# A change to a kernel

A Trainium2 kernel in Tile. Each change is traced through the code before it is run; then its result is given, and at the end why.

## The inputs

From the reference program:

~~~python
D_MODEL = 1024
BATCH = 1
SEQ = 512
DEPTH = 1
CHUNK = 64
Q_BLOCK = 128
N_MEM = 256
MIX_WIDTH = D_MODEL
FOX_WIDTH = MIX_WIDTH // 2
HGRN_WIDTH = MIX_WIDTH - FOX_WIDTH
FOX_HEAD_DIM = 64
FOX_HEADS = FOX_WIDTH // FOX_HEAD_DIM
HGRN_KEY_DIM = 128
HGRN_HEADS = HGRN_WIDTH // HGRN_KEY_DIM
HGRN_VAL_DIM = HGRN_WIDTH // HGRN_HEADS
X_HEADS = 4
X_HEAD_DIM = D_MODEL // X_HEADS
D_FF = 4 * D_MODEL
EPS = 1e-6
SPLITS = (FOX_WIDTH, FOX_WIDTH, FOX_WIDTH, FOX_HEADS, HGRN_WIDTH, HGRN_WIDTH, HGRN_WIDTH, HGRN_WIDTH)
IN_COLS = sum(SPLITS)
kernel_name = "hymba_fox_hgrn2_memory_block"
_drawn_inputs = setup_inputs
def setup_inputs(seed: int = 0) -> dict:
    key = jax.random.key(seed)
    ks = jax.random.split(key, 20)
    nrm = lambda k, shape, s: jax.random.normal(k, shape, jnp.float32) * s
    gain = lambda k, shape: 1.0 + 0.02 * jax.random.normal(k, shape, jnp.float32)
    return {
        "x": nrm(ks[0], (BATCH, SEQ, D_MODEL), 1.0),
        "mem": nrm(ks[1], (BATCH, N_MEM, D_MODEL), 1.0),
        "norm_mix_g": gain(ks[2], (DEPTH, D_MODEL)),
        "w_in": nrm(ks[3], (DEPTH, D_MODEL, IN_COLS), D_MODEL ** -0.5),
        "fox_f_bias": 1.0 + 0.1 * jax.random.normal(ks[4], (DEPTH, FOX_HEADS), jnp.float32),
        "hgrn_lb_logits": nrm(ks[5], (DEPTH + 1, HGRN_WIDTH), 0.1),
        "hgrn_norm_g": gain(ks[6], (DEPTH, HGRN_VAL_DIM)),
        "w_out": nrm(ks[7], (DEPTH, MIX_WIDTH, D_MODEL), MIX_WIDTH ** -0.5),
        "norm_x_g": gain(ks[8], (DEPTH, D_MODEL)),
        "norm_mem_g": gain(ks[9], (DEPTH, D_MODEL)),
        "w_xq": nrm(ks[10], (DEPTH, D_MODEL, D_MODEL), D_MODEL ** -0.5),
        "w_xkv": nrm(ks[11], (DEPTH, D_MODEL, 2 * D_MODEL), D_MODEL ** -0.5),
        "w_xo": nrm(ks[12], (DEPTH, D_MODEL, D_MODEL), D_MODEL ** -0.5),
        "norm_ff_g": gain(ks[13], (DEPTH, D_MODEL)),
        "w1": nrm(ks[14], (DEPTH, D_MODEL, D_FF), D_MODEL ** -0.5),
        "w2": nrm(ks[15], (DEPTH, D_FF, D_MODEL), D_FF ** -0.5),
        "final_norm_g": gain(ks[16], (D_MODEL,)),
    }
def setup_inputs(seed=0):
    import zlib
    import numpy as np
    out = dict(_drawn_inputs(seed))
    spreads = {}
    factors = {'norm_mix_g': 3.644,
     'fox_f_bias': 2.781,
     'hgrn_lb_logits': 8.0,
     'hgrn_norm_g': 6.769,
     'norm_x_g': 8.0,
     'norm_mem_g': 8.0,
     'norm_ff_g': 11.574,
     'final_norm_g': 8.212}
    for name, (base, spread) in spreads.items():
        noise = np.random.default_rng([zlib.crc32(name.encode()), seed]).standard_normal(out[name].shape)
        drawn = base * np.exp(spread * noise) if base else spread * noise
        out[name] = __import__('jax').numpy.asarray(drawn.astype(out[name].dtype))
    for name, factor in factors.items():
        out[name] = (out[name] * factor).astype(out[name].dtype)
    return out
~~~

## The kernel

This version passes the check below. Parts that the changes do not touch are left out, as marked.

~~~python
from collections import deque
from contextlib import ExitStack, nullcontext
import concourse.bass as bass
import concourse.tile as tile
from concourse import mybir
from concourse._compat import with_exitstack
from concourse.masks import make_identity
F32 = mybir.dt.float32
R = mybir.dt.float32r
U8 = mybir.dt.uint8
AF = mybir.ActivationFunctionType
ALU = mybir.AluOpType
# ... lines 13 to 15 left out
NT = S // P
D = 1024
KC = D // P
# ... lines 19 to 60 left out
):
    nc = tc.nc
    te, ve, ac, gp = nc.tensor, nc.vector, nc.scalar, nc.gpsimd
# ... lines 64 to 66 left out
    cp = ctx.enter_context(tc.tile_pool(name="cp", bufs=1))
# ... lines 68 to 70 left out
    ap_ = ctx.enter_context(tc.tile_pool(name="ap", bufs=4))
# ... lines 72 to 156 left out
    def behind(at, first, why):
        tc.add_manual_dep(at.ins, first.ins.name, order_only, reason=why)
    def split_behind(name, what, first):
        if (name, what) in at_split:
            behind(at_split[name, what], first, "split later")
        else:
            pinned[name, what] = first
    def split_made(name, what, at):
        at_split[name, what] = at
        if (name, what) in pinned:
            behind(at, pinned[name, what], "split later")
    def split_of(hi, lo, raw, name=None):
        def split(what="hl"):
            at = None
            if "h" in what:
                at = ac.activation(hi, raw, AF.Copy)
# ... lines 173 to 180 left out
        return split
# ... lines 182 to 219 left out
        stream.append(tuple([u[x] for u in units] for x in range(2)))
# ... lines 221 to 244 left out
        stream.append(tuple([u[x] for u in parts] for x in range(2)))
# ... lines 246 to 296 left out
    def next_panel():
        while len(stream) < len(specs) and sum(parts_of(i) for i in range(state["used"], len(stream) + 1)) <= 4:
            for split in load_next():
                with ahead(PW):
                    split()
# ... lines 302 to 309 left out
    def gemm_fm(ps, wt, col, ahi, alo, n=S, order=range(KC), begun=False, late=False):
# ... lines 311 to 320 left out
    def gemm_tm(ps, wt, ahi, alo, tb, nk=KC):
# ... lines 322 to 396 left out
    ac.activation(act0, zero[:, 0:1], AF.Identity)
    first = load_next((4, 2), more_x)
# ... lines 399 to 410 left out
    def rstd_of(ms, n, name, r=None, scale=1.0, eng=gp):
        e = sm(n, name + "e")
        eng.tensor_scalar(e, ms, scale, EPS, op0=ALU.mult, op1=ALU.add)
        if r is None:
            r = sm(n, name)
        gp.tensor_tensor(r, e, mhalf[:, 0:n], op=ALU.pow)
        return r
    def norm_rows(t, name):
# ... lines 419 to 423 left out
        r = rstd_of(ms[:, 0:1], 1, name + "r")
        ve.tensor_scalar(t, t, r, None, op0=ALU.mult)
# ... lines 426 to 443 left out
    park = ap_.tile([P, KC, S], F32, tag="act", name="park")
# ... lines 445 to 457 left out
        r, c = int(rc[0]), int(rc[1])
        n0 = g * HG + c * WT
        return w_xq[r * S : (r + 1) * S, n0 : n0 + WT].rearrange("(k p) n -> p k n", p=P)
    wsum = {}
    def sum_jobs(kind, g):
        block = {"u": block1, "d": block2, "q": block_q}[kind]
        shape = [P, 2, S] if kind == "d" else [P, UK, WT]
        for name in SUMS:
            wsum[kind, g, name] = drp.tile(shape, F32, name=f"ws{kind}{g}{name}")
        def first(name):
            dma = nc.sync.dma_start(wsum[kind, g, name], block(g, SUMS[name][0]))
            copied.add((kind, g, name))
            return dma
        def sums():
            for name, (_, b) in SUMS.items():
                while (kind, g, name) not in copied:
                    copies.popleft()()
                src = wsum[kind, g, b] if b in SUMS else block(g, b)
                more = {"max_dma_last_dim": 2048} if b in SUMS else {}
                yield gp.dma_start(wsum[kind, g, name], src, accum_op=ALU.add, **more)
        return [lambda name=name: first(name) for name in SUMS], sums()
    class Presum:
        def __init__(self):
            self.jobs, self.spent, self.next, self.at = deque(), 0.0, PACE[0][0], None
        def emit(self):
            while self.jobs:
                dma = next(self.jobs[0], None)
                if dma is None:
                    self.jobs.popleft()
                    continue
                sync = mybir.DependencyInfo(mybir.DependencyClass.Sync, mybir.DependencyReason.DATA)
                tc.add_manual_dep(dma.ins, self.at.ins.name, sync, reason="presum")
                if self.spent >= PACE[-1][0]:
                    tc.keep_in_program_order(dma)
                if len(self.jobs) > 1:
                    self.jobs[0], self.jobs[1] = self.jobs[1], self.jobs[0]
                return dma
        def tick(self, us, at):
            self.spent, self.at = self.spent + us, at
            while self.jobs and self.spent >= self.next:
                gap = next(gap for begin, gap in reversed(PACE) if self.next >= begin)
                if gap is None:
                    self.next = min(begin for begin, _ in PACE if begin > self.next)
                    continue
                self.emit()
                self.next += gap
            return us
    presum = Presum()
    sets = [sum_jobs("q", 1)]
    for g in range(DFF // HG):
        if g + 1 in SEVEN:
            sets.append(sum_jobs("u", g + 1))
        sets.append(sum_jobs("d", g))
    copies.extend(sets[0][0])
    for i in range(1, len(sets), 2):
        for some in zip(*(c for c, _ in sets[i : i + 2])):
            copies.extend(some)
    presum.jobs.extend(j for _, j in sets)
    ms0 = sm(NT, "ms0")
    gv = cp.tile([P, 33], F32, name="gv")
    lmx, lden = sm(4, "lmx"), sm(4, "lden")
    le = cp.tile([P, 2, 4], F32, name="le")
    lb, oml = cp.tile([P, 4], F32, name="lb"), cp.tile([P, 4], F32, name="oml")
    xps = {}
    def x_T(c):
        xps[c] = (tr, sc, pvt)[(0, 0, 1, 1, 2, 0, 0, 1)[c]](f"xn{c}")
        for tb in range(NT):
            te.transpose(xps[c][:, tb * P : (tb + 1) * P], xt[:, tb, c * P : (c + 1) * P], ident)
    def x_hi(c):
        ac.activation(hn_hi[:, c, :], xps[c], AF.Identity, scale=g_mix[:, c : c + 1])
    def x_lo(c):
        ve.scalar_tensor_tensor(hn_lo[:, c, :], xps[c], g_mix[:, c : c + 1], f(hn_hi[:, c, :]), op0=ALU.mult, op1=ALU.subtract)
    def x_park(c):
        part, dst = c // 2, park[:, c, :]
        if c % 2 == 0:
            ac.activation(dst, xps[c], AF.Copy)
        else:
            ve.tensor_copy(dst, xps[c])
        parked.add(c)
        if c ^ 1 in parked:
# ... lines 538 to 544 stand in the diff
    gmp = pvt("gmp")[:, 0:KC]
    te.transpose(gmp, gmr, ident[0:KC, 0:KC])
    g_mix = cp.tile([P, KC], F32, name="g_mix")
    with tc.manual_schedule(engines={mybir.EngineType.Activation, mybir.EngineType.DVE}):
        ve.tensor_copy(g_mix, gmp)
        x_T(0)
        for _ in range(WARM2):
            te.matmul(warm, one_w, one_x, start=True, stop=True)
        first[0]("vl")
        x_hi(0)
        x_lo(0)
        wt0 = stream[0]
        state["used"] = 1
        gfps = [mm(f"gf{i}") for i in range(2)]
        def rows_of(c, w, a, begin=False):
            for i in range(2):
                at = te.matmul(gfps[i], chunk(w, c, slice(i * P, (i + 1) * P)), a[:, c, :], start=begin, stop=False)
            return at
        rows_of(0, wt0[0], hn_hi, True)
        x_T(1)
        x_hi(1)
        first[1]("vl")
        x_lo(1)
# ... lines 568 to 574 stand in the diff
            gps.append(sc("gps", (P,)))
            te.transpose(gps[0], rows, ident)
        def l_soft():
            ve.tensor_copy(gv, gps[0][:, 0:33])
            ve.tensor_tensor(lmx, gv[:, 25:29], gv[:, 29:33], ALU.max)
            ve.tensor_tensor(le, gv[:, 25:33].rearrange("p (r k) -> p r k", r=2), lmx.unsqueeze(1).to_broadcast([P, 2, 4]), ALU.subtract)
            ac.activation(le, le, AF.Exp)
        def l_bounds():
            ve.tensor_tensor(lden, le[:, 0, :], le[:, 1, :], ALU.add)
            ve.reciprocal(lden, lden)
            ve.tensor_tensor(lb, le[:, 0, :], lden, ALU.mult)
            ve.tensor_scalar(oml, lb, -1.0, 1.0, op0=ALU.mult, op1=ALU.add)
        jobs = (
            (),
            (lambda: x_park(0), lambda: x_park(1)),
# ... lines 590 to 597 stand in the diff
            if c in (1, 2):
                rows_of(c, wt0[0], hn_hi)
                rows_of(c, wt0[1], hn_hi)
                at = rows_of(c, wt0[0], hn_lo)
                for _ in range(2):
                    presum.tick(3 * S / 2400, at)
            for g in gfg if c > 2 else ():
                next(g)
            if c + 2 < KC:
                x_T(c + 2)
                if c + 3 == KC:
                    rows_T()
                if c < 2:
                    first[c + 2]()
                x_hi(c + 2)
                x_lo(c + 2)
            for job in jobs[c]:
                job()
        for g in gfg:
            assert next(g, None) is None
        wt1 = stream[1]
        state["used"] = 2
        third = load_next()
        gfps.append(mm("gf2"))
        gf2 = gemm_fm(gfps[2], wt1, 0, hn_hi, hn_lo)
        for _ in range(GF):
            next(gf2)
        fb = cp.tile([P, FH], F32, name="fb")
        gp.tensor_copy(fb[:, 0:NT], r0)
        gp.dma_start(fb, fox_f_bias[0].partition_broadcast(P))
        pb = sc("rbc")
        for tb in range(NT):
# ... lines 630 to 636 stand in the diff
        Fg, Mv, Sa, Ag = [], [], [], []
        for hp in range(2):
            Fg.append(s4([2, S], f"F{hp}"))
            Mv.append(s4([2, S], f"mov{hp}"))
            Sa.append(s4([2, S], f"sta{hp}"))
        def kt_(h):
            return (Sa, Mv)[h % 2][h // 2][:, h % 2, :]
        def qt_(h):
            return (Mv, Sa)[h % 2][h // 2][:, h % 2, :]
        sg = [t2(f"sg{h}") for h in range(4)]
        def gate(h):
            ve.tensor_tensor(sg[h], gfps[h], rbc, ALU.mult)
            ac.activation(sg[h], sg[h], AF.Sigmoid)
        def forget(h):
            F_ = Fg[h // 2][:, h % 2, :]
            ac.activation(F_, sg[h], AF.Identity, scale=oml[:, h : h + 1], bias=lb[:, h : h + 1])
            ac.activation(kt_(h), F_, AF.Identity, scale=-1.0, bias=1.0)
# ... lines 654 to 659 stand in the diff
        third[0]()
        third[1]()
        run_now(gf3)
        gate(2)
        for h in range(3):
            forget(h)
    g_x, g_mem, g_ff, g_h = gv[:, 0:8], gv[:, 8:16], gv[:, 16:24], gv[:, 24:25]
    gate(3)
    forget(3)
    mx_hi = act_tile("mx_hi")
    nr0 = sm(NT, "nr0")
    ve.tensor_scalar(nr0, r0, -1.0, None, op0=ALU.mult)
    hsum, hdif = {}, {}
# ... lines 673 to 679 stand in the diff
        ve.tensor_tensor(hdif["5"], A2b, A2a, ALU.subtract)
        ve.tensor_tensor(hdif["6"], hdif["5"], A1a, ALU.add)
        ve.tensor_tensor(hdif["3"], hdif["6"], A1b, ALU.subtract)
        ve.tensor_tensor(hdif["7"], A1a, A2a, ALU.subtract)
    def token_parts():
        hs = [t.rearrange("p k (h n) -> p (k h) n", h=2) for t in (mx_hi, mx_lo)]
        for i, name in enumerate("5637"):
            hi, lo = hsum[name] = [t[:, 4 * i : 4 * i + 4, :] for t in hs]
            sign = -1.0 if name == "6" else 1.0
            ac.activation(hi, hdif[name], AF.Copy, scale=sign)
            ve.scalar_tensor_tensor(lo, hdif[name], sign, f(hi), op0=ALU.mult, op1=ALU.subtract)
        for name, ks, h in (("1", slice(0, 4), h1), ("2", slice(4, 8), h1), ("4", slice(4, 8), h2)):
            hsum[name] = hn_hi[:, ks, h], hn_lo[:, ks, h]
    for hp in range(2):
        wt = next_panel()
        if hp == 0:
            early_sum()
        if hp == 1:
            second_sum()
            token_sums()
            mx_lo = act_tile("mx_lo")
            token_parts()
        for j in range(2):
            h = 2 * hp + j
            ps = mm(f"gq{h}")
            run_now(gemm_fm(ps, wt, j * P, hn_hi, hn_lo))
            ve.tensor_tensor(qt_(h), ps, rbc, ALU.mult)
            at = ac.activation(qt_(h), qt_(h), AF.Silu)
    split_behind("5a", "h", at)
    def proj_tm(dst, n0, func, name):
        wt = next_panel()
        for tp in range(2):
            ps = mm(f"{name}{n0}{tp}", (2, WT))
            for j in range(2):
                yield from gemm_tm(ps[:, j, :], wt, hn_hi, hn_lo, 2 * tp + j)
            for j in range(2):
                tb = 2 * tp + j
                ac.activation(dst(tb, n0), ps[:, j, :], func, scale=r0[:, tb : tb + 1])
    def proj_wide(dsts, func, name):
        pss = [mm(f"{name}{tb}") for tb in range(NT - 1)] + [pvt(f"{name}3")]
        n = S // len(dsts)
        def done(tb, ps):
            for i, dst in enumerate(dsts):
                ac.activation(dst(tb), ps[:, i * n : (i + 1) * n], func, scale=r0[:, tb : tb + 1])
        yield from gemm_wide(pss, hn_hi, hn_lo, done)
    iv = [s4([2, S], f"iv{t}") for t in range(2)]
    gg = []
    fvt = []
    z = sm(32, "z")
    z3 = z.rearrange("p (t h) -> p t h", h=FH)
    def proj_ff():
        wt = next_panel()
        dst = new_fv()
        for tb in range(NT):
            ps = mm(f"gi0{tb}", (WT + FH,))
            yield from gemm_tm(ps, wt, hn_hi, hn_lo, tb)
            ac.activation(dst(tb), ps[:, 0:WT], AF.Identity, scale=r0[:, tb : tb + 1])
            ve.scalar_tensor_tensor(z3[:, tb, :], ps[:, WT : WT + FH], r0[:, tb : tb + 1], fb, op0=ALU.mult, op1=ALU.add)
    def new(lst, name):
        lst.extend((k4 if name == "gg" else s4)([2, S], f"{name}{t}") for t in range(2))
        return
        yield
    def new_fv():
        t = s4([NT, WT], f"fv{len(fvt)}")
        fvt.append(t)
        return lambda tb, n0=0: t[:, tb, :]
    U, W = [], []
    def seven(names):
        def tok(ts, tb):
            return ts[tb // 2][:, tb % 2, :]
        def done(name, t, ps):
            if name == "1":
                ac.activation(tok(iv, t), ps, AF.Identity, scale=r0[:, t : t + 1])
            elif name == "2":
                ve.scalar_tensor_tensor(tok(iv, t), ps, r0[:, t : t + 1], tok(iv, t), op0=ALU.mult, op1=ALU.add)
            elif name == "4":
                ac.activation(tok(iv, 2 + t), ps, AF.Identity, scale=r0[:, 2 + t : 3 + t])
            elif name in "56":
                ac.activation(tok(gg, t + (2 if name == "5" else 0)), ps, AF.Copy)
            else:
# ... lines 760 to 799 left out
        at = ve.tensor_tensor(Ac[hp], dgs[hp], id64.unsqueeze(1).to_broadcast([P, 8, 64]), ALU.mult)
# ... lines 801 to 803 left out
    split_behind("5a", "l", at)
    split_behind("5b", "l", at)
# ... lines 806 to 812 left out
        ac.activation(za, za, AF.Exp, scale=-1.0)
        ac.activation(za, za, AF.Ln, bias=1.0)
        ve.scalar_tensor_tensor(lf, z, 0.0, za, op0=ALU.min, op1=ALU.subtract)
        ve.tensor_copy(pre[:, 0:8], lf[:, 0:8])
        for tb in range(1, NT - 1):
# ... lines 818 to 826 left out
        for tb in range(NT):
# ... lines 828 to 833 left out
    def mixes(m):
        out_ = []
        for hp in range(2):
            mix = t2(f"mix{hp}{m}", F32, (NT, P))
            mv_ = halves(mix.rearrange("p c t -> p (c t)"), m)
            ac.activation(mv_[:, :, 0, :], halves(kt_(2 * hp), m)[:, :, 0, :], AF.Copy)
            at = ac.activation(mv_[:, :, 1, :], halves(qt_(2 * hp + 1), m)[:, :, 1, :], AF.Copy)
            out_.append(mix)
        if m == 1:
            split_behind("5b", "h", at)
        return out_
    mixed = mixes(mlev[0])
    for li, m in enumerate(mlev):
# ... lines 847 to 866 left out
        for hp, ps in enumerate(lvs):
# ... lines 868 to 875 left out
            else:
# ... lines 877 to 881 left out
                for r in (lo_, hi_):
                    ac.activation(A_[r, :, r], Ac[hp][r], AF.Copy)
                ve.tensor_copy(A_[lo_, 0:4, hi_], ps[lo_, :, 0, :])
                ve.tensor_copy(A_[hi_, 4:8, lo_], ps[hi_, :, 1, :])
            for t, first in ((Sa[hp], 0), (Mv[hp], m)):
                step, back = (S + m, S - m) if first == 0 else (S - m, S + m)
                part = bass.AP(t.tensor, t.offset + first, [list(t.ap[0]), [step, 2], [2 * m, S // (2 * m)], [1, m]])
                by = bass.AP(F_.tensor, F_.offset + m - first, [list(F_.ap[0]), [back, 2], [2 * m, S // (2 * m)], [0, m]])
# ... lines 890 to 896 left out
    def keys_behind():
        if 1 in at_k and 1 in at_step:
            order_only = mybir.DependencyInfo(mybir.DependencyClass.NoSync, mybir.DependencyReason.DATA)
            tc.add_manual_dep(at_k[1].ins, at_step[1].ins.name, order_only, reason="first step first")
    def copies_behind():
        if 0 in at_kh and NT - 2 in at_square:
            for at in at_kh[0]:
                behind(at, at_square[NT - 2], "squares first")
            at_kh[0] = []
        if at_exp2 and 3 in at_kl:
            for at, first in zip((*at_kh[3], *at_kl[3]), (at_exp2[0],) * 4 + (at_exp2[1],) * 2):
                behind(at, first, "step first")
            at_kl.pop(3)
    def fox_proj(p):
# ... lines 911 to 913 left out
        ps = mm(f"pq{p}")
        yield from gemm_fm(ps, wt, 0, hn_hi, hn_lo)
        t = ts[:, 0:S]
        ve.scalar_tensor_tensor(t, ps, 0.125, rbc, op0=ALU.mult, op1=ALU.mult)
        for j in range(2):
            r, r2 = slice(64 * j, 64 * j + 64), slice(64 - 64 * j, 128 - 64 * j)
            ac.activation(fq[p][j][r, :], t[r, :], AF.Copy)
# ... lines 921 to 925 left out
        ps = mm(f"pk{p}")
# ... lines 927 to 930 left out
        for j in range(2):
            r, r2 = slice(64 * j, 64 * j + 64), slice(64 - 64 * j, 128 - 64 * j)
            at = ac.activation(kh[r, j, :], t[r, :], AF.Copy)
            at2 = ac.activation(kh[r2, j, :], t[r, :], AF.Copy)
# ... lines 935 to 937 left out
            if (p, j) == (0, 1):
                behind(at, at_state[-1], "state first")
# ... lines 940 to 945 left out
    for hp in range(2):
# ... lines 947 to 949 left out
        at_pa = ac.activation(Ag[hp][:, 4:8, :], pa, AF.Copy)
        if hp == 1:
            split_behind("13b", "h", at_pa)
# ... lines 953 to 968 left out
    def to_mix(c, rec):
# ... lines 970 to 973 left out
        ac.activation(mx_hi[:, 4:8, cs], pr, AF.Identity, scale=g_h)
        ve.scalar_tensor_tensor(mx_lo[:, 4:8, cs], pr, g_h, f(mx_hi[:, 4:8, cs]), op0=ALU.mult, op1=ALU.subtract)
    def k_T(c):
        pk = tr(f"pk{c}", (4, P))
        for h in range(4):
            te.transpose(pk[:, h, :], kt_(h)[:, c * P : (c + 1) * P], ident)
        kts[c] = t2(f"kt{c}", F32, (4, P))
        if c == 0:
            split_behind("13b", "l", ve.tensor_copy(kts[c], pk))
        else:
            ac.activation(kts[c], pk, AF.Copy)
    kts = {}
    k_T(0)
    fill.run(F4)
    fill.until("iv")
    for c in range(NT):
        cs = slice(c * P, (c + 1) * P)
        it = iv[c // 2][:, c % 2, :].rearrange("p (h v) -> p h v", v=P)
        gt = gg[c // 2][:, c % 2, :].rearrange("p (h v) -> p h v", v=P)
        po = sc(f"po{c}", (4, P))
        for h in range(4):
            te.matmul(po[:, h, :], Ag[h // 2][:, (h % 2) * 4 + c, :], it[:, h, :], start=True, stop=c == 0)
            if c > 0:
                te.matmul(po[:, h, :], qt_(h)[:, cs], St[:, h, :], start=False, stop=True)
        if c < NT - 1:
            pst = sc(f"pst{c}", (4, P))
            for h in range(4):
                te.matmul(pst[:, h, :], kts[c][:, h, :], it[:, h, :], start=True, stop=True)
            if c < NT - 2:
                k_T(c + 1)
            with ahead(P2):
                Sn = t2(f"S{c}", F32, (4, P))
                if c == 0:
                    ve.tensor_copy(Sn, pst)
                else:
                    for h in range(4):
                        at_S = ve.scalar_tensor_tensor(
                            Sn[:, h, :], St[:, h, :], Fg[h // 2][:, h % 2, c * P : c * P + 1], pst[:, h, :], op0=ALU.mult, op1=ALU.add
                        )
                    at_state.append(at_S)
                    if c == NT - 2:
                        split_behind("14b", "l", at_S)
                St = Sn
        with ahead(P1):
            hs = sm(4, f"hs{c}")
            for h in range(4):
                j = t2(f"hj{c}{h}", F32, (P,))
                at = ac.activation(j, po[:, h, :], AF.Square, scale=128.0 ** -0.5, accum_out=hs[:, h : h + 1])
            at_square[c] = at
            if c == NT - 2:
                copies_behind()
            hr = rstd_of(hs, 4, f"hr{c}")
            rec = t2(f"rec{c}", F32, (4, P))
            for h in range(4):
                ve.scalar_tensor_tensor(rec[:, h, :], po[:, h, :], hr[:, h : h + 1], gt[:, h, :], op0=ALU.mult, op1=ALU.mult)
        if c >= NT - 2:
            to_mix(*pending)
        fill.run(H1)
        if c == NT - 2:
            fill.until("proj0")
        if c == NF:
            fox_rows(0)
        if c == MT:
            load_mem(1)
        if c == 1:
            to_mix(*pending)
        pending = (c, rec)
        fill.run(H2)
    me, me_hi, me_lo, xvh, xvl, kTh, kTl = [], [], [], [], [], [], []
    def mem_T(c0):
        ps = mm(f"mnt{c0}", (2, M))
        for c in (c0, c0 + 1):
            for t in range(2):
                te.transpose(ps[:, c - c0, t * P : (t + 1) * P], mt[t][:, c * P : (c + 1) * P], ident)
        for c in (c0, c0 + 1):
            hc, lc = chunk(me_hi, c, slice(0, M)), chunk(me_lo, c, slice(0, M))
            ac.activation(hc, ps[:, c - c0, :], AF.Identity, scale=g_mem[:, c : c + 1])
            ve.scalar_tensor_tensor(lc, ps[:, c - c0, :], g_mem[:, c : c + 1], f(hc), op0=ALU.mult, op1=ALU.subtract)
    def mem_v(j):
        if j == 0:
            xvh.extend(s4([D], f"xvh{t}", R) for t in range(2))
# ... lines 1055 to 1061 stand in the diff
        wt = next_panel()
        kT = k4([2, 2, M], f"kT{j}", R)
        whi, wlo = wt
        for i in range(2):
            ps, sl = mm(f"xk{j}{i}", (2, M)), slice(i * P, (i + 1) * P)
            for k in range(KC):
                both = me[k // 2][:, :, k % 2, :]
                te.matmul(ps, chunk(whi, k, sl), both, start=k == 0, stop=False, skip_group_check=True)
                at = te.matmul(ps[:, 0, :], chunk(wlo, k, sl), both[:, 0, :], start=False, stop=k == KC - 1, skip_group_check=True)
                yield presum.tick(3 * M / 2400, at)
            t = t2(f"xkt{j}{i}", F32, (M,))
            ac.activation(t, ps[:, 1, :], AF.Copy)
            ve.tensor_tensor(t, ps[:, 0, :], t, ALU.add)
            ac.activation(kT[:, 0, i], t, AF.Copy)
            ve.tensor_tensor(kT[:, 1, i], t, f(kT[:, 0, i]), ALU.subtract)
        kTh.append(kT[:, 0])
        kTl.append(kT[:, 1])
    pairs = [(p, tb) for p in range(4) for tb in range(NT)]
    prob, probT, fpv = {}, {}, {}
    def fox_bias(u):
        p, tb, j = u
        h, n = 2 * p + j, (tb + 1) * P
        bi = t2(f"bi{h}{tb}")
        prob[u] = bi
        ts_ = slice(tb * P, n)
        gp.tensor_scalar(bi[:, 0:n], fF[h][:, 0:n], -1.0, Ft[:, tb, h : h + 1], op0=ALU.mult, op1=ALU.add)
        gp.affine_select(out=bi[:, ts_], in_=bi[:, ts_], compare_op=ALU.is_ge, fill=NEG, base=0, pattern=[[-1, P]], channel_multiplier=1)
    def fox_scores(p, tb):
        n = (tb + 1) * P
        ts_ = slice(tb * P, n)
        kh, kl = fk[p]
        for j in range(2):
            ps = sc(f"ps{2 * p + j}{tb}")
            te.matmul(ps[:, 0:n], fq[p][j][:, ts_], kh[:, j, 0:n], start=True, stop=False)
            te.matmul(ps[:, 0:n], fq[p][j][:, ts_], kl[:, j, 0:n], start=False, stop=True)
            fox_softmax((p, tb, j), ps)
    def fox_softmax(u, ps):
        p, tb, j = u
        h, n = 2 * p + j, (tb + 1) * P
        with ahead(P3):
            b = prob[u][:, 0:n]
            mx = sm(1, f"mx{h}{tb}")
            ve.tensor_tensor_reduce(out=b, in0=ps[:, 0:n], in1=b, scale=-1.0, scalar=-NEG, op0=ALU.add, op1=ALU.min, accum_out=mx)
            den = sm(1, f"dn{h}{tb}")
            at_exp = ac.activation(b, b, AF.Exp, bias=mx, scale=-1.0, accum_out=den)
            ve.reciprocal(den, den)
            at = ve.tensor_scalar(b, b, den, None, op0=ALU.mult)
        if (p, tb) == (0, 0):
            at_step[j] = at
            if j == 1:
                keys_behind()
        if (p, tb, j) == (1, 2, 1):
            split_behind("19a", "h", at_exp)
        if (p, tb, j) == (2, 1, 1):
            at_exp2.append(at_exp)
            at_exp2.append(at)
            copies_behind()
    LATER = {(0, 1): ("16a",), (2, 1): ("21a",)}
    LATER.update({(2, 2): ("22a",), (3, 1): ("24b",), (3, 2): ("25a",), (3, 3): ("26a",)})
    def fox_T(u):
        p, tb, j = u
        h, n = 2 * p + j, (tb + 1) * P
        pt = tr(f"pt{h}{tb}")
        for sb in range(tb + 1):
            ss = slice(sb * P, (sb + 1) * P)
            te.transpose(pt[:, ss], prob[u][:, ss], ident)
        with ahead(P4):
            probT[u] = t2(f"pts{h}{tb}")
            if j == 0:
                at = ac.activation(probT[u][:, 0:n], pt[:, 0:n], AF.Copy)
            else:
                at = ve.tensor_copy(probT[u][:, 0:n], pt[:, 0:n])
        for name in LATER.get((p, tb), ()):
            split_behind(name, "hl"[j], at)
    def fox_out(p, tb):
        if tb == 0:
            fpv[p] = pvt(f"pv{p}")
        pv = fpv[p]
        ts_ = slice(tb * P, (tb + 1) * P)
        for sb in range(tb + 1):
# ... lines 1142 to 1150 left out
        if tb == NT - 1:
            at_h = ac.activation(mx_hi[:, p, :], pv, AF.Copy)
            at_l = ve.tensor_tensor(mx_lo[:, p, :], pv, f(mx_hi[:, p, :]), ALU.subtract)
            if p == 3:
                split_behind("26b", "h", at_h)
                split_behind("26b", "l", at_l)
# ... lines 1157 to 1164 left out
    for n in range(len(pairs) + 2):
        if n < len(pairs):
            p, tb = pairs[n]
            if tb == 0:
                fill.until(f"proj{p}")
                if p == 0:
                    fill.add(proj_tm(new_fv(), WT, AF.Identity, "fv"), "fv256")
# ... lines 1172 to 1208 left out
    def residual(src_hi, src_lo, g, dst, name, ssq, order, nlast, after=None, hooks={}, open_end=False):
# ... lines 1210 to 1222 left out
        def rest():
# ... lines 1224 to 1226 left out
            for c in range(KC):
# ... lines 1228 to 1236 left out
                ac.activation(hi_, src, AF.Identity, scale=g[:, c : c + 1])
# ... lines 1238 to 1253 left out
        for tb in range(NT):
# ... lines 1255 to 1261 left out
    def x1_early():
        dif.append(s4([UK, WT], "xdif"))
        dif7.append(s4([UK, WT], "xdif7"))
        for k in range(UK):
            ac.activation(dif[0][:, k, :], hTc(k)[:, h2], AF.Identity, scale=g_x[:, k : k + 1])
# ... lines 1267 to 1277 left out
    def x1_sums():
# ... lines 1279 to 1282 left out
        def step(c0, h, op):
            for k in range(UK):
                at = ve.scalar_tensor_tensor(d[:, k, :], hTc(c0 + k)[:, h], g_x[:, c0 + k : c0 + k + 1], d[:, k, :], op0=ALU.mult, op1=op)
                if (c0, h) == (UK, h1):
                    behind(at, at_max[0, 0], "first maximum first")
        def parts(name, sign):
            hi, lo = x1s[name]
            ac.activation(hi, d, AF.Copy, scale=sign)
# ... lines 1291 to 1295 left out
        for k in range(UK):
            ac.activation(hi[:, k, :], d7[:, k, :], AF.Identity, scale=g_x[:, k : k + 1])
# ... lines 1298 to 1307 left out
    def x_proj(h):
        wt = next_panel()
        for i in range(2):
# ... lines 1311 to 1313 left out
            ac.activation(a, ps, AF.Copy)
# ... lines 1315 to 1318 left out
    def q_out(h, tp, src, sign):
# ... lines 1320 to 1323 left out
        ac.activation(a, src, AF.Copy, scale=sign)
# ... lines 1325 to 1330 left out
    def q_product(g, name):
# ... lines 1332 to 1336 left out
        ps = qbank[b]
# ... lines 1338 to 1346 left out
        if name == "1":
            bank("V")
            with ahead(P1):
                at = ac.activation(qbank["V"], ps, AF.Copy)
            if (1, 1) in at_xexp:
                behind(at, at_xexp[1, 1], "softmax first")
        elif name == "2":
            split_behind("38a", "l", q_out(2 * g, 0, ps, 1.0))
        elif name == "4":
            t = t2(f"xt4{g}", F32, (2, M))
            ac.activation(t, qbank["U"], AF.Copy)
            ve.tensor_tensor(t, ps, t, ALU.add)
            q_out(2 * g, 1, t, 1.0)
        elif name == "5":
            y5s[g] = t2(f"xy5{g}", F32, (2, M))
            ac.activation(y5s[g], ps, AF.Copy)
        elif name == "6":
            with ahead(P1):
                ac.activation(qbank["Y"], ps, AF.Copy)
# ... lines 1366 to 1373 left out
    r1 = rstd_of(ms1, NT, "r1", scale=1.0 / D)
    gp.tensor_scalar(r16, r1, 1.0 / 16.0, 0.0, op0=ALU.mult, op1=ALU.add)
    def x_scores(h, tp):
        ps = sc(f"xs{h}{tp}", (2, M))
# ... lines 1378 to 1395 left out
        if (h, tp) == (2, 1):
            split_behind("39b", "h", at)
# ... lines 1398 to 1408 left out
    def x_out(h, pth, ptl):
        for vb in range(2):
# ... lines 1411 to 1413 left out
            for mc in range(2):
                te.matmul(ps, xvh[mc][:, vs], pth[:, mc, :], start=mc == 0, stop=False)
                te.matmul(ps, xvh[mc][:, vs], ptl[:, mc, :], start=False, stop=False)
                te.matmul(ps, xvl[mc][:, vs], pth[:, mc, :], start=False, stop=mc == 1)
            ac.activation(o_hi[:, c, :], ps, AF.Copy)
# ... lines 1419 to 1423 left out
        ps = tr(f"ht{c}")
        for tb in range(NT):
            te.transpose(ps[:, tb * P : (tb + 1) * P], hTc(c)[:, tb * P : (tb + 1) * P], ident)
        return ps
    def tok_copy(c, ps):
        for tb in range(NT):
            d, s_ = acc[tb][:, c * P : (c + 1) * P], ps[:, tb * P : (tb + 1) * P]
            if tb % 2 == 0 or c > 5:
                ac.activation(d, s_, AF.Copy)
# ... lines 1433 to 1440 left out
    for h in range(4):
# ... lines 1442 to 1458 left out
        for mc in range(2):
            ac.activation(pth[:, mc, :], xpT[h][mc], AF.Copy)
# ... lines 1461 to 1485 left out
    def add_unit(key, shape):
# ... lines 1487 to 1490 left out
        def load():
# ... lines 1492 to 1503 left out
            if (kind, g) == ("u", 1):
                tc.keep_in_program_order(dma)
                order_only = mybir.DependencyInfo(mybir.DependencyClass.NoSync, mybir.DependencyReason.DATA)
                tc.add_manual_dep(dma.ins, first_dma[-1].ins.name, order_only, reason="first group first")
            box.append(raw)
        def prep():
# ... lines 1510 to 1513 left out
            with ahead(0 if late else PW):
                split = split_of(unit[0], unit[1], box[0])()
                if late:
                    order_only = mybir.DependencyInfo(mybir.DependencyClass.NoSync, mybir.DependencyReason.DATA)
                    tc.add_manual_dep(split.ins, copyY[g].ins.name, order_only, reason="copy first")
# ... lines 1519 to 1543 left out
    def split_first(part, what="hl"):
# ... lines 1545 to 1564 left out
        at = order.index(key)
# ... lines 1566 to 1576 left out
    def square(ps, out_, sign=1.0):
        ac.activation(out_, ps, AF.Relu, scale=sign)
# ... lines 1579 to 1585 left out
    def mlp_up0():
# ... lines 1587 to 1589 left out
        for name in FIRST:
# ... lines 1591 to 1603 left out
            if name == "1":
                ac.activation(qa[:, :, h1], ps, AF.Copy)
            elif name == "2":
                q2_sum.append(ps)
            elif name == "5":
                y5 = t2("y50", F32, (2, HS))
                ac.activation(y5, ps, AF.Copy)
            elif name == "6":
                copyY[0] = ac.activation(bank["Y"], ps, AF.Copy)
# ... lines 1613 to 1621 left out
    def mlp_up(g):
# ... lines 1623 to 1629 left out
        def joined(out_, ps, i):
            ac.activation(out_[:, i, :], ps[:, two], AF.Copy)
            ve.tensor_tensor(out_[:, i, :], ps[:, one], out_[:, i, :], ALU.add)
        for name in PRODUCTS:
# ... lines 1634 to 1639 left out
            parts = "lh" if name in "523" else "hl"
# ... lines 1641 to 1648 left out
            if name == "1":
                open_("V")
                for v, ps in zip(bank["V"], pss):
                    ac.activation(v, ps, AF.Copy)
# ... lines 1653 to 1656 left out
            elif name == "6":
                for y, ps in zip(bank["Y"], pss):
                    copyY[g] = ac.activation(y, ps, AF.Copy)
# ... lines 1660 to 1675 left out
    def x_scaled(c):
        if c > 5:
            x67[c] = t2(f"xg{c}")
        ac.activation(x67[c] if c > 5 else hTc(c), hTc(c), AF.Identity, scale=g_ff[:, c : c + 1])
# ... lines 1680 to 1683 left out
    def x_dif(name, first, second, op, chunks):
        t = xd[name]
        for c in chunks[::2]:
            n = 1 if 6 in (c + second[0], c + (first or second)[0]) else 2
            for i in range(0, 2, n):
                o = t[:, c + i : c + i + n, :]
                a = o if first is None else x_view(c + i + first[0], n, first[1])
                ve.tensor_tensor(o, a, x_view(c + i + second[0], n, second[1]), op)
# ... lines 1692 to 1699 left out
    def x_hi_of(n, ks=slice(0, UK)):
        ac.activation(xsum[n][0][:, ks, :], xd[n][:, ks, :], AF.Copy, scale=-1.0 if n == "6" else 1.0)
# ... lines 1702 to 1724 left out
    def behind_w4(at, n):
        order_only = mybir.DependencyInfo(mybir.DependencyClass.NoSync, mybir.DependencyReason.DATA)
        tc.add_manual_dep(at.ins, at_w4[n].ins.name, order_only, reason="first group first")
    def hidden_part(g, name):
# ... lines 1729 to 1731 left out
        with ahead(PE7 if (g, name) == hb_order[-1] else 0):
            at = ac.activation(hb[:, 0], src, AF.Copy, scale=sign)
# ... lines 1734 to 1759 left out
    def mlp_down(gs):
        end = gs[-1] == NG - 1
        banks = {}
        for name in CLOSING if end else PRODUCTS:
# ... lines 1764 to 1768 left out
            for g, t in [(g, t) for t in range(2) for g in gs] if rows_first else [(g, t) for g in gs for t in range(2)]:
# ... lines 1770 to 1787 left out
                if name == "1":
                    banks["V", t] = (mm, pvt)[t](f"V{g}{t}")
                    ac.activation(banks["V", t], ps, AF.Copy)
                for rows, half, sign in goes:
                    with ahead(0 if end else PE7):
                        at = add_to(ps, rows, half, t, sign)
                    if rows_first and t == 0:
                        order_only = mybir.DependencyInfo(mybir.DependencyClass.NoSync, mybir.DependencyReason.DATA)
                        tc.add_manual_dep(at.ins, at_lo[0].ins.name, order_only, reason="last low half first")
# ... lines 1797 to 1802 left out
    def last_product(gs, banks):
# ... lines 1804 to 1813 left out
        with tc.manual_schedule(engines={mybir.EngineType.Activation, mybir.EngineType.DVE}):
# ... lines 1815 to 1819 left out
            for tb, (half, o, r_) in enumerate(deferred):
# ... lines 1821 to 1823 left out
                tc.add_manual_dep(at.ins, at_u0[0].ins.name, order_only, reason="product 4 first")
# ... lines 1825 to 1848 left out
        ve.tensor_tensor_reduce(out=o, in0=a, in1=a, scale=1.0 / D, scalar=v0, op0=ALU.mult, op1=ALU.add, accum_out=v)
# ... lines 1850 to 1855 left out
    def scale_a(tb, o, r):
        _, cs, ag = fin[tb]
        ac.activation(o[:, cs], ag, AF.Identity, scale=r)
# ... lines 1859 to 1861 left out
    def scale_b(tb, half, o, r, src=None):
# ... lines 1863 to 1870 left out
        if tb not in fin:
# ... lines 1872 to 1919 left out
    with tc.manual_schedule(engines={mybir.EngineType.Activation, mybir.EngineType.DVE}):
# ... lines 1921 to 1927 left out
        ac.activation(hi7, src7, AF.Identity, scale=g_ff[:, c : c + 1])
# ... lines 1929 to 1954 left out
        for c, ps in zip((KC - 2, KC - 1), toks):
# ... lines 1956 to 1967 left out
    def scale_rows():
        for tb in range(NT):
# ... lines 1970 to 1981 left out
        for tb in (2, 3, 0, 1):
            ac.activation(acc[tb], acc[tb], AF.Copy, scale=e2[:, tb : tb + 1])
# ... lines 1984 to 2021 left out
~~~

## The check

Each version is built for the chip and then run in the instruction-level simulator with its race detector on. The run must end, and the outputs must be finite and agree with the reference within bounds. A version can fail by a data race, a semaphore race, a deadlock, NaN or inf, wrong values, a read of memory that it has not written, or a refusal by the build. The simulator fills memory that was never written with NaN and refuses most reads of bytes that still belong to an earlier tile. Tile gives a tile its slot at its first write; tiles of one tag take their slots in the order in which the code first writes them, while other ready work may be reordered; a deadlock over slots is found when the kernel is built. The race detector takes semaphore waits and drains, with what follows from them, as order. Queue order serves between TensorE's matmuls and transposes, except in the row-tile case below; on another engine it does not order a compute instruction's write after an earlier compute instruction's read, whatever the distance. It also counts as data races, when nothing orders them, two engines on one PSUM bank and 32-partition quadrant, reads included; two matmuls from different row tiles of one tiling mode into one bank and quadrant; and two Pool instructions in which different Q7 cores both read or both write the same 16 partitions, the cores being counted from each operand's start partition. A wait on an engine's compute instruction covers its earlier compute instructions. Most reads of SBUF or PSUM bytes last written under another tensor's name are refused, padding included.

## Change 1, to the kernel above

~~~diff
--- before.py
+++ after.py
@@ -538,7 +538,7 @@
             gp.dma_start(xTd[part], park[:, 2 * part : 2 * part + 2, :])
     def x_sq(tb):
         junk = s4([D], f"x0j{tb}")
-        if tb < 2:
+        if tb < 3:
             ac.activation(junk, xt[:, tb, :], AF.Square, scale=1.0 / 32.0, accum_out=ms0[:, tb : tb + 1])
         else:
             ve.tensor_tensor_reduce(out=junk, in0=xt[:, tb, :], in1=xt[:, tb, :], scale=1.0 / D, scalar=0.0, op0=ALU.mult, op1=ALU.add, accum_out=ms0[:, tb : tb + 1])
@@ -568,7 +568,7 @@
         rows_of(0, wt0[1], hn_hi)
         rows_of(0, wt0[0], hn_lo)
         gfg = [gemm_fm(gfps[i], wt0, i * P, hn_hi, hn_lo, order=range(3, KC), begun=True) for i in range(2)]
-        second, gps = [], []
+        second, gps, at_second = [], [], []
         r0t = cp.tile([P, 2, NT], F32, name="r0")
         r0, r16 = r0t[:, 0, :], r0t[:, 1, :]
         def rows_T():
@@ -590,8 +590,8 @@
             (first[4], lambda: second.extend(load_next())),
             (first[5], lambda: x_sq(0), lambda: x_park(3)),
             (lambda: x_park(2),),
-            (lambda: second[0]("h"), lambda: x_sq(2), lambda: second[0]("l"), lambda: x_sq(1), lambda: x_sq(3), lambda: rstd_of(ms0, NT, "r0", r0, eng=ve)),
-            (lambda: second[1]("hl"), l_soft),
+            (lambda: second[0]("hl"), lambda: x_sq(1), lambda: x_sq(3)),
+            (lambda: at_second.append(second[1]("hl")), lambda: x_sq(2), lambda: rstd_of(ms0, NT, "r0", r0, eng=ve), l_soft),
             (),
         )
         for c in range(KC):
@@ -630,7 +630,6 @@
             te.transpose(pb[:, tb * P : (tb + 1) * P], r0[:, tb : tb + 1].to_broadcast([P, P]), ident)
         rbc = cp.tile([P, S], F32, name="rbc")
         ve.tensor_copy(rbc, pb)
-        x_park(7)
         run_now(gf2)
         gfps.append(mm("gf3"))
         gf3 = gemm_fm(gfps[3], wt1, P, hn_hi, hn_lo)
@@ -654,6 +653,7 @@
         x_park(4)
         x_park(6)
         gate(0)
+        x_park(7)
         gate(1)
         l_bounds()
         x_park(5)
@@ -673,7 +673,8 @@
     h1, h2 = slice(0, WT), slice(WT, S)
     def token_sums():
         for c in range(KC):
-            ac.activation(park[:, c, :], park[:, c, :], AF.Identity, scale=g_mix[:, c : c + 1])
+            at = ac.activation(park[:, c, :], park[:, c, :], AF.Identity, scale=g_mix[:, c : c + 1])
+            behind(at, at_second[0], "split first")
         A1a, A2a, A1b, A2b = (park[:, ks, h] for ks in (slice(0, 4), slice(4, 8)) for h in (h1, h2))
         for name in "5637":
             hdif[name] = k4([4, WT], f"hd{name}")
@@ -1055,7 +1056,9 @@
             xvl.extend(s4([D], f"xvl{t}", R) for t in range(2))
         js = slice(j * S, (j + 1) * S)
         def done(t, ps):
-            ac.activation(xvh[t][:, js], ps, AF.Copy)
+            at = ac.activation(xvh[t][:, js], ps, AF.Copy)
+            if (j, t) == (0, 1):
+                split_behind("19b", "h", at)
             ve.tensor_tensor(xvl[t][:, js], ps, f(xvh[t][:, js]), ALU.subtract)
         yield from gemm_wide([mm(f"xv{j}{t}") for t in range(2)], me_hi, me_lo, done)
     def mem_k(j):
~~~

### Trace

1. The diff, in order.
- `x_sq`: tb=2 moves from a DVE reduce to an ACT Square. It touches `x0j2` (`s4`) and `ms0[:, 2:3]`.
- `at_second`: a new Python list.
- `jobs[5]`/`jobs[6]`: the splits of `second[0]` become one "hl" call. `x_sq(2)` and `rstd_of` move into job 6, ahead of `l_soft`.
- `x_park(7)`: moves from after `ve.tensor_copy(rbc, pb)` to between `gate(0)` and `gate(1)`. It touches `xps[7]` (an `sc` tile) and `park[:, 7, :]`.
- `token_sums`: each scaling ACTIVATE gets an order edge to `at_second[0]`.
- `mem_v.done`: the copy for (j, t) = (0, 1) is registered as the instruction that split "19b" "h" must follow.

2. `x_sq(2)` value. ACT squares `xt * 1/32` and sums it, giving sum(x²)/1024. The DVE form used `scale=1.0 / D` with D=1024, which is the same number. Operands are SBUF in and out with an fp32 accumulator column, the form already used for tb 0 and 1. The Trainium skill's ScalarE page gives ACTIVATE such an accumulator output along the free dimension. Columns 0, 1 and 2 now come from ACT and column 3 from DVE; the bytes are disjoint.

3. Is every column of `ms0` written before `rstd_of` reads it? The loop runs job c in trip c. Trip 3 runs `x_sq(0)`; trip 5 runs `x_sq(1)` and `x_sq(3)`; trip 6 runs `x_sq(2)` and then `rstd_of(ms0, NT, "r0", r0, eng=ve)`. All four writers are traced before the DVE read, so Tile derives semaphores for all four columns. `r0` is first read at `gp.tensor_copy(fb[:, 0:NT], r0)` and in the `pb` transposes, both after the loop.

4. Can the fixed ACT and DVE orders deadlock in jobs 5 and 6? ACT runs second[0] hi, square 1, second[1] hi, square 2, Exp. DVE runs second[0] lo, reduce 3, second[1] lo, the `e` scale, then the `l_soft` chain. DVE's low parts wait on ACT's high parts, `e` waits on square 2, and Exp waits on the DVE subtract. Each wait points to an item earlier in this joint order. The junk tiles are first written 0, 1, 3, 2, and each has one accessor, so a reused slot waits on an earlier square only. No loop forms. The split's exact lines are left out, but `first[c + 2]()` already uses the default "hl".

5. `gps` is read by `ve.tensor_copy(gv, gps[0][:, 0:33])` in trip 6, directly after the `e` scale. That scale waits only for squares, and the squares need no `sc` bank. `pb = sc("rbc")` is written after the loop, so a free bank arrives.

6. `x_park(7)`. `xps` picks tr, tr, sc, sc, pvt, tr, tr, sc for c = 0..7, so the `sc` order is xn2, xn3, xn7, gps, rbc. Does holding xn7 longer starve a later `sc` tile? In the earlier order the DVE read of xn7 already stood after the DVE copy of `pb`, so rbc could not have depended on xn7's release without deadlock. Between the old and new places the code opens `gf3` (tag `mm`) and SBUF tiles, with no further `sc` tile. The new place waits only on transposes issued in trip 5.

7. Does `gf3` need a bank that the moved copy blocks? `run_now(gf3)` follows `gate(0)` and `gate(1)` in the code. `gate(0)` stands before `x_park(7)` on DVE, and `gate(1)` reads `gfps[1]`, complete by the end of the loop. The moved copy waits on nothing from `gf3`, so its bank is still freed.

8. The park DMA. `x_park` starts `gp.dma_start(xTd[part], ...)` at whichever half of a pair comes second. Chunk 6 now runs first, with 7 not yet in `parked`, so no DMA issues; chunk 7 then finds 6 and issues part 3. Both halves are written before it. Part 2 still closes at `x_park(5)`. `token_sums` overwrites `park[:, 7, :]` much later, which Tile orders after the DMA's read.

9. `behind(at, at_second[0], ...)`. Is `at_second[0]` a real instruction? `split_of(...)()` elsewhere has its result used as `split.ins`, so a split returns an instruction, and trip 6 fills the list before `token_sums` runs at hp == 1. `load_next` itself is left out. The edge is order-only, from a later instruction to an earlier one, and that earlier split waits for nothing in `token_sums`, so it closes no cycle. If the split returns its DVE part, the edge is cross-engine. The local `at` in `token_sums` does not shadow the outer one in hp's loop.

10. `split_behind("19b", "h", at)`. The edge puts the ACT high split of half b of panel 19 after the copy of `xv01`. Could that copy need panel 19? That would be a cycle. The stream's `specs` and the fill order are left out. From what is printed, "19a" is tied to the softmax of pair (1, 2), and the copies in `fox_T` tie "16a" to pair (0, 1) and "21a" to (2, 1). `next_panel` admits four parts at a time, so panel 19 is split while an earlier panel is multiplied. If `mem_v(0)` consumes panel 18 or earlier, the chain is product, copy, split 19b, next product: acyclic. No printed line makes `mem_v(0)` the user of panel 19. The copy itself needs only its matmuls and `xvh`. The delayed split holds its raw buffer longer, which makes a later load wait and does not reverse an edge.

11. Data under 19b: the edge changes order only. RAW and WAR semaphores on the split's halves and on `xvh` stay Tile's. `done` keeps the copy before the subtract that reads `f(xvh[t][:, js])`.

12. Weighing. No race, unwritten read or value change is found. The riskiest element is the 19b edge, which would deadlock if panel 19 fed `mem_v(0)`; the printed lines do not show that. The riskiest moved read, xn7, is closed by the absence of any new `sc` tile between the old and new positions, together with the old DVE order after `ve.tensor_copy(rbc, pb)`. The forecast is a pass, with deadlock as the remaining risk.

Verdict before the run: it passes the check (chance of passing: 83 in 100).

### Result

The version passed the check.

## Why change 1 passed

A near version read memory that it had not written, or went out of bounds:

~~~text
RuntimeError: Attempt to read data for sbuf tensor r0_285 (id: 35) accessed memory that's uninitialized
~~~

From that version to this one:

~~~diff
--- before.py
+++ after.py
@@ -569,5 +569,5 @@
         rows_of(0, wt0[0], hn_lo)
         gfg = [gemm_fm(gfps[i], wt0, i * P, hn_hi, hn_lo, order=range(3, KC), begun=True) for i in range(2)]
-        second, gps = [], []
+        second, gps, at_second = [], [], []
         r0t = cp.tile([P, 2, NT], F32, name="r0")
         r0, r16 = r0t[:, 0, :], r0t[:, 1, :]
@@ -592,5 +592,5 @@
             (lambda: x_park(2),),
             (lambda: second[0]("hl"), lambda: x_sq(1), lambda: x_sq(3)),
-            (lambda: second[1]("hl"), l_soft),
+            (lambda: at_second.append(second[1]("hl")), lambda: x_sq(2), lambda: rstd_of(ms0, NT, "r0", r0, eng=ve), l_soft),
             (),
         )
@@ -674,5 +674,6 @@
     def token_sums():
         for c in range(KC):
-            ac.activation(park[:, c, :], park[:, c, :], AF.Identity, scale=g_mix[:, c : c + 1])
+            at = ac.activation(park[:, c, :], park[:, c, :], AF.Identity, scale=g_mix[:, c : c + 1])
+            behind(at, at_second[0], "split first")
         A1a, A2a, A1b, A2b = (park[:, ks, h] for ks in (slice(0, 4), slice(4, 8)) for h in (h1, h2))
         for name in "5637":
@@ -1056,5 +1057,7 @@
         js = slice(j * S, (j + 1) * S)
         def done(t, ps):
-            ac.activation(xvh[t][:, js], ps, AF.Copy)
+            at = ac.activation(xvh[t][:, js], ps, AF.Copy)
+            if (j, t) == (0, 1):
+                split_behind("19b", "h", at)
             ve.tensor_tensor(xvl[t][:, js], ps, f(xvh[t][:, js]), ALU.subtract)
         yield from gemm_wide([mm(f"xv{j}{t}") for t in range(2)], me_hi, me_lo, done)
~~~

The place most easily broken was the statistics chain. The change takes `x_sq(2)` and `rstd_of(ms0, NT, "r0", r0, eng=ve)` out of the job entry that held them, so they must reappear before `r0` is read by `gp.tensor_copy(fb[:, 0:NT], r0)` and the `pb` transposes. The entry `(lambda: at_second.append(second[1]("hl")), lambda: x_sq(2), lambda: rstd_of(...), l_soft)` puts them back. Trips 3, 5, 5 and 6 then fill columns 0, 1, 3 and 2 of `ms0`, and `gp.tensor_tensor(r, e, mhalf[:, 0:n], op=ALU.pow)` writes `r0` inside trip 6, before either reader is traced.

The near version has only `(lambda: second[1]("hl"), l_soft)` there. Nothing printed then writes `r0` or `ms0[:, 2:3]`, and the simulator reports uninitialized data in `r0_285`, the `r0` tile. The message does not name the reading instruction; likely the copy into `fb`.

The deciding rule comes from the message and the stated check: most reads of bytes never written are refused, the read of `r0_285` here among them. The other differing lines, the `behind` edges and the "19b" edge, only add order and do not bear on that message.

On a chip. No chip run of this version is shown, and a pass in the simulator leaves that open.

The trace in hindsight. Step 3 decided it: it lists all four writers of `ms0` and places `rstd_of` before the readers of `r0`, the very line the near version lacks. Step 9 rested on the left-out `load_next`, and on the split returning an instruction; step 10 rested on the left-out `specs` and fill order, and its "panel 18 or earlier" was a supposition. The pass settles that neither edge deadlocks in the build or the simulator, and that the longer-held `xn7` tile and the `gps` tile starve no later `sc` tile.

To carry over. When a change moves jobs between entries of a schedule list, check that each removed call reappears once, and that every column it fills is written before the first reader of the result.
